# A change to a kernel

A Trainium2 kernel in raw Bass. Each change is traced through the code before it is run; then its result is given, and at the end why.

## The inputs

From the reference program:

~~~python
D_MODEL = 1024
BATCH = 1
SEQ = 512
DEPTH = 1
N_MEM = 256
GDN_HEADS = 8
GDN_DK = 128
GDN_DV = 128
GDN_KW = GDN_HEADS * GDN_DK
GDN_VW = GDN_HEADS * GDN_DV
SHORT_CONV = 4
CHUNK = 64
CONV_CH = D_MODEL
CONV_WIDTH = 31
XATTN_HEADS = 4
XATTN_HD = D_MODEL // XATTN_HEADS
D_FF = 2816
QKV_W = 2 * GDN_KW + GDN_VW
IN_SIZES = (QKV_W, GDN_VW, GDN_HEADS, GDN_HEADS, 2 * CONV_CH, 2 * D_MODEL)
IN_WIDTH = QKV_W + GDN_VW + 2 * GDN_HEADS + 2 * CONV_CH + 2 * D_MODEL
DN_ALPHA = (2 * DEPTH) ** 0.25
DN_BETA = (8 * DEPTH) ** -0.25
LN_EPS = 1e-5
RMS_EPS = 1e-6
_first_inputs = first_inputs
_narrow_inputs = first_inputs
HEAD_DIM = 64
RET_HEADS = 8
NSA_HEADS = 8
NSA_KV_HEADS = 2
NSA_GROUP = NSA_HEADS // NSA_KV_HEADS
D_RET = RET_HEADS * HEAD_DIM
D_NSA = NSA_HEADS * HEAD_DIM
D_MIX = D_RET + D_NSA
D_KV = NSA_KV_HEADS * HEAD_DIM
N_BRANCH = 3
RET_CHUNK = 128
ROPE_THETA = 10000.0
CMP_BLOCK = 32
CMP_STRIDE = 16
CMP_HIDDEN = 256
SLC_BLOCK = 64
SLC_TOPK = 16
EPS = 1e-6
def setup_inputs(seed=0):
    out = dict(first_inputs(seed))
    for name, value in second_inputs(seed + 1).items():
        if name != "x":
            out[name + "_2"] = value
    for name, value in third_inputs(seed + 2).items():
        if name != "x":
            out[name + "_3"] = value
    return out
def setup_inputs(seed=0):
    import zlib
    import numpy as np
    out = dict(_drawn_inputs(seed))
    spreads = {}
    factors = {'b_gate_3': 8.0}
    for name, (base, spread) in spreads.items():
        noise = np.random.default_rng([zlib.crc32(name.encode()), seed]).standard_normal(out[name].shape)
        drawn = base * np.exp(spread * noise) if base else spread * noise
        out[name] = __import__('jax').numpy.asarray(drawn.astype(out[name].dtype))
    for name, factor in factors.items():
        out[name] = (out[name] * factor).astype(out[name].dtype)
    return out
~~~

## The kernel

This version passes the check below. Parts that the changes do not touch are left out, as marked.

~~~python
import numpy as np
import concourse.bass as bass
from concourse import mybir
F32 = mybir.dt.float32
F32R = mybir.dt.float32r
ACT = mybir.ActivationFunctionType
ALU = mybir.AluOpType
AX = mybir.AxisListType
P = 128
T = 512
D = 1024
KC = D // P
NT = T // P
DFF = 2816
FC = DFF // P
N_MEM = 256
ALPHA = 2.0 ** 0.25
LN_EPS = 1e-5
RMS_EPS = 1e-6
NEG = -1e30
GDN_HEADS = 8
GDN_DK = 128
# ... lines 23 to 27 left out
HD = 64
# ... lines 29 to 36 left out
MLA_QK = 96
# ... lines 38 to 46 left out
FIRST_TILE, TILES = {}, {}
# ... lines 48 to 67 left out
class Signal:
    def __init__(self, sem):
        self.sem, self.base, self.pending, self.times = sem, 0, 0, 1
    def at(self, n):
        return n + self.base
    def n(self, by=1, times=1):
        self.pending += by * times
        return by
class Kernel:
    def __init__(self, nc, dram):
        self.nc, self.dram = nc, dram
        self.signals = {}
        at = (nc.sbuf_base + 63) // 64 * 64
        def place(name, shape, dt, offset):
            return nc.alloc_sbuf_tensor_at(name, shape, dt, offset=offset)
        tile = 16 * P * 4
        self.raw = place("weights_raw", [P, 2, 16, P], F32, at)
        self.whi = place("weights_hi", [P, 2, 16, P], F32R, at + 2 * tile)
        self.wlo = place("weights_lo", [P, 2, 16, P], F32R, at + 4 * tile)
        at += 6 * tile
        self.xhi = place("x_hi", [P, KC, T], F32R, at)
        self.xlo = place("x_lo", [P, KC, T], F32R, at + KC * T * 4)
        self.pair = place("pair_scratch", [P, 2 * KC, T], F32, at)
        at += 2 * KC * T * 4
        self.A = place("arena", [P, 56, T], F32, at)
# ... lines 93 to 98 stand in the diff
        self.vecs = place("vecs", [P, N_VEC], F32, at)
        at += (N_VEC * 4 + 31) // 32 * 32
        self.small = place("small", [P, 1184], F32, at)
        at += 1184 * 4
        assert at <= nc.sbuf_usable_end
        self.ps = nc.alloc_psum_tensor("psum", [P, 8, 512], F32)
    def s(self, name):
        if name not in self.signals:
            self.signals[name] = Signal(self.nc.alloc_semaphore(name))
        return self.signals[name]
    def eps(self, value):
        return self.vec("eps", {LN_EPS: 0, RMS_EPS: 1, 1.0: 2, 64 * RMS_EPS: 3}[value])
# ... lines 111 to 114 left out
    def end_block(self):
        for s in self.signals.values():
            s.base += s.pending
            s.pending = 0
# ... lines 119 to 121 left out
def tile_loop(eng, names, body, unroll=False, peeled=0):
    first, n = span(names)
    pairs = (n - peeled - 2) // 2
    done = peeled
# ... lines 126 to 134 left out
def stream_load(K, sp, name, between=None):
# ... lines 136 to 146 left out
def split_hi(K, act, g, uses, slot, times):
# ... lines 148 to 152 left out
    K.nc.scalar.activation(K.whi[:, slot, :, :], K.raw[:, slot, :, :], ACT.Copy).then_inc(K.s("hi_ready").sem, 1)
def stream_split_lo(K, pool, name, after=None, ahead=False):
# ... lines 155 to 168 left out
def stream_act(K, act, name, evac=None, unroll=False, first=None, ahead=False):
# ... lines 170 to 179 left out
def stream_dve(K, dve, name, evac, unroll=False):
    tile_loop(dve, name, lambda t, g, uses, slot, times: evac(t, g, slot, times), unroll)
def three_products(K, out, whi, wlo, xhi, xlo, start, stop):
    K.nc.tensor.matmul(out, whi, xhi, start=start, stop=False)
    K.nc.tensor.matmul(out, whi, xlo, start=False, stop=False)
    return K.nc.tensor.matmul(out, wlo, xhi, start=False, stop=stop)
def stream_pe(K, pe, name, n=T, t0=0, split=False, x=None, ready="x_split", mid=None):
    xhi, xlo = x or (K.xhi, K.xlo)
    free = [K.s("bank_free_0"), K.s("bank_free_1")]
    done = [K.s("first_done"), K.s("tile_done")]
# ... lines 190 to 202 left out
        slot = g % 2
# ... lines 204 to 208 left out
                pe.wait_ge(K.s("x_hi_done").sem, K.s("x_hi_done").at(1))
# ... lines 210 to 224 left out
def wait_bank(K, eng, g, j):
    eng.wait_ge(K.s(("first_done", "tile_done")[j]).sem, g + 1)
# ... lines 227 to 239 left out
        def _(act):
            split_hi(K, act, 0, 1, 0, 1)
            nc.scalar.nop().then_inc(K.s("bank_free_0").sem, K.s("bank_free_0").n(2))
        @block.vector
        def _(dve):
            nc.vector.nop().then_inc(K.s("bank_free_1").sem, K.s("bank_free_1").n(2))
    K.end_block()
class FirstSplit:
    def __init__(self, K):
        self.K = K
    def pool(self, pool):
        K = self.K
        pool.wait_ge(K.s("hi_ready").sem, 1)
        K.nc.gpsimd.tensor_tensor(K.wlo[:, 0, :, :], K.raw[:, 0, :, :], K.whi[:, 0, :, :].bitcast(F32),
                                  ALU.subtract).then_inc(K.s("lo_ready").sem, 1)
    def act(self, act):
        pass
    def dve(self, dve):
        for i in range(2):
            dve.wait_ge(self.K.s(f"x_in_{i}").sem, 16)
        split_chunks(self.K, dve, 0)
def split_ready(K, dve, c, unit, x, ready, n):
    hi, lo = x
    done, split = K.s("y_hi_done"), K.s("y_split")
# ... lines 264 to 268 left out
def split_chunks(K, dve, unit, n=KC, width=T, x=None, own=KC):
    s, other = K.s("x_hi_done"), K.s("x_hi_act")
    xhi, xlo = x or (K.xhi, K.xlo)
# ... lines 272 to 284 left out
            K.s("x_split").sem, K.s("x_split").n())
def cast_chunks(K, act, unit, own, width=T, x=None):
    s = K.s("x_hi_act")
    xhi, xlo = x or (K.xhi, K.xlo)
    units = unit if isinstance(unit, list) else [unit + c for c in range(KC)]
    for c in range(own, KC):
        K.nc.scalar.activation(xhi[:, c, :width], K.A[:, units[c], :width], ACT.Copy).then_inc(s.sem, s.n())
def phase_ffn_in(K, name, weight=0.5, norm=None):
    nc = K.nc
    ahead = "half" if isinstance(norm, ShiftedAffine) else False
# ... lines 295 to 298 left out
        def _(sp):
            stream_load(K, sp, name)
            if isinstance(norm, FirstSplit):
                sp.wait_ge(K.s("loaded").sem, 48)
        @block.gpsimd
        def _(pool):
            if norm:
                norm.pool(pool)
            stream_split_lo(K, pool, name, ahead=ahead)
        @block.tensor
        def _(pe):
            stream_pe(K, pe, name, split=norm is not None)
# ... lines 311 to 337 left out
def phase_ffn_out(K, name):
# ... lines 339 to 341 left out
    norm = ShiftNorm(K, first + n - 1, lambda eng, c: eng.wait_ge(s("sum_taken").sem, s("sum_taken").at(c + 1)),
# ... lines 343 to 345 left out
        def _(sp):
            stream_load(K, sp, name)
        @block.gpsimd
        def _(pool):
            stream_split_lo(K, pool, name, after=norm.pool_tile)
            norm.pool_last(pool)
        @block.scalar
        def _(act):
            stream_act(K, act, name, lambda t, g, slot, times: norm.act_tile(act, t), True)
            norm.act_last(act)
# ... lines 356 to 396 left out
class ShiftNorm:
    MEAN, VAR, FACTOR, EARLY = 4, 5, 7, 2
    def __init__(self, K, last, wait_chunk, squares, scratch, shift_bank, t0=0, alpha=ALPHA):
        self.K, self.last, self.wait_chunk, self.squares, self.t0, self.alpha = K, last, wait_chunk, squares, t0, alpha
        self.total, self.moved, self.total_sq, self.mean_sq = [scratch[:, i, :] for i in range(4)]
        self.shift = K.ps[:, shift_bank, :]
# ... lines 403 to 407 left out
    def wait_centred(self, eng, c):
# ... lines 409 to 411 left out
        else:
            self.wait_chunk(eng, c)
# ... lines 414 to 417 left out
        K, s, v = self.K, self.K.s, self.K.nc.vector
# ... lines 419 to 437 left out
    def dve_last(self, dve):
        K, s, v = self.K, self.K.s, self.K.nc.vector
        mean = K.ps[:, self.MEAN, :]
        dve.wait_ge(s("mean_ready").sem, s("mean_ready").at(1))
        v.tensor_copy(self.mean_sq, mean).then_inc(s("mean_copied").sem, s("mean_copied").n())
        dve.wait_ge(s("mean_copied").sem, s("mean_copied").at(1))
        v.tensor_tensor(self.mean_sq, self.mean_sq, mean, ALU.mult).then_inc(s("mean_squared").sem, s("mean_squared").n())
        dve.wait_ge(s("var_ready").sem, s("var_ready").at(1))
        dve.wait_ge(s("mean_squared").sem, s("mean_squared").at(1))
        v.tensor_tensor(self.mean_sq, self.mean_sq, K.ps[:, self.VAR, :], ALU.subtract).then_inc(s("var_made").sem, s("var_made").n())
        for c in range(self.EARLY):
            v.tensor_tensor(self.chunk(c), self.chunk(c), mean, ALU.subtract).then_inc(s("shifted").sem, s("shifted").n())
    def pe_mid(self, pe, t):
        K, s = self.K, self.K.s
        if t == 2:
            pe.wait_ge(s("shift_sum").sem, s("shift_sum").at(3))
            K.nc.tensor.matmul(self.shift, K.mat("mean"), self.total, start=True, stop=True).then_inc(
                s("shift_ready").sem, s("shift_ready").n())
    def pe_last(self, pe):
        K, s, mm = self.K, self.K.s, self.K.nc.tensor.matmul
# ... lines 458 to 466 left out
    def square(self, act, chunks):
        s = self.K.s
        for c in chunks:
            self.wait_centred(act, c)
            self.K.nc.scalar.activation(self.squares[:, c, :], self.chunk(c), ACT.Square).then_inc(s("squared").sem, s("squared").n())
    def act_tile(self, act, t):
        if t - self.t0 == 2:
            self.square(act, range(0, 5))
# ... lines 475 to 486 stand in the diff
            pool.wait_ge(s("squared").sem, s("squared").at(c + 1))
            if c >= 2:
# ... lines 489 to 491 left out
    def pool_tile(self, pool, t):
        if t - self.t0 == 2:
            self.add_squares(pool, range(1, 5))
        if t - self.t0 == 3:
            self.add_squares(pool, range(5, 7))
    def pool_last(self, pool):
        split_lo_half(self.K, pool, self.last + 2, 0)
def split_hi_half(K, act, g, half):
    if g >= N_TILES:
        return
    slot, rows = g % 2, slice(8 * half, 8 * half + 8)
    if not half:
        act.wait_ge(K.s(f"raw_loaded_{slot}").sem, (g // 2 + 1) * 16)
        act.wait_ge(K.s("tile_done").sem, g - 1)
    ins = K.nc.scalar.activation(K.whi[:, slot, rows, :], K.raw[:, slot, rows, :], ACT.Copy)
    if half:
        ins.then_inc(K.s("hi_ready").sem, 1)
def hi_ahead(K, act, name):
    for half in range(2):
        split_hi_half(K, act, FIRST_TILE[name] + 1, half)
def lo_ahead(K, pool, name):
    for half in range(2):
        split_lo_half(K, pool, FIRST_TILE[name] + 1, half)
def split_lo_half(K, pool, g, half):
    if g >= N_TILES:
        return
    slot, rows = g % 2, slice(8 * half, 8 * half + 8)
    pool.wait_ge(K.s("hi_ready").sem, g + 1)
    ins = K.nc.gpsimd.tensor_tensor(K.wlo[:, slot, rows, :], K.raw[:, slot, rows, :], K.whi[:, slot, rows, :].bitcast(F32),
                                    ALU.subtract)
# ... lines 522 to 554 stand in the diff
        self.banks_free = banks_free
        self.K, self.src, self.mean_bank, self.var_bank = K, src, mean_bank, var_bank
        self.wait_chunk = wait_chunk
        self.sums = scratch
# ... lines 559 to 568 left out
        K, s = self.K, self.K.s
# ... lines 570 to 581 left out
    def stats_act(self, act):
        K, s = self.K, self.K.s
# ... lines 584 to 589 left out
        K.nc.scalar.activation(K.ps[:, self.FACTOR, :], K.ps[:, self.var_bank, :], ACT.Abs_reciprocal_sqrt,
                               bias=K.eps(LN_EPS))
    def stats_dve(self, dve):
        K, s = self.K, self.K.s
        dve.wait_ge(s("mean_ready").sem, s("mean_ready").at(1))
        for c in range(KC):
            K.nc.vector.tensor_tensor(K.A[:, self.src + c, :], K.A[:, self.src + c, :], K.ps[:, self.mean_bank, :],
                                      ALU.subtract).then_inc(s("centred").sem, s("centred").n())
def split_one(K, dve, c, unit, ready, n):
    dve.wait_ge(ready.sem, ready.at(n))
    K.nc.vector.tensor_copy(K.xhi[:, c, :], K.A[:, unit, :]).then_inc(K.s("x_hi_done").sem, K.s("x_hi_done").n())
def split_lows(K, pool, first_unit, also=None):
    for c in range(KC):
        pool.wait_ge(K.s("x_hi_done").sem, K.s("x_hi_done").at(c + 1))
        if also:
            pool.wait_ge(also.sem, also.at(c + 1))
        K.nc.gpsimd.tensor_tensor(K.xlo[:, c, :], K.A[:, first_unit + c, :], K.xhi[:, c, :].bitcast(F32),
                                  ALU.subtract).then_inc(K.s("x_split").sem, K.s("x_split").n())
class Affine:
    def __init__(self, K, src, g, b, func=ACT.Identity, split=True):
        self.K, self.src, self.g, self.b, self.func, self.split = K, src, g, b, func, split
    def act(self, act):
        K, s = self.K, self.K.s
        for c in range(KC):
            act.wait_ge(s("scaled").sem, s("scaled").at(c + 1))
            x = K.A[:, self.src + c, :]
            K.nc.scalar.activation(K.xhi[:, c, :], x, self.func, bias=K.vec(self.b, c), scale=K.vec(self.g, c)).then_inc(
                s("x_hi_done").sem, s("x_hi_done").n())
            K.nc.scalar.activation(x, x, self.func, bias=K.vec(self.b, c), scale=K.vec(self.g, c)).then_inc(
                s("normed").sem, s("normed").n())
    def dve(self, dve):
        K, s = self.K, self.K.s
        for c in range(KC):
            x = K.A[:, self.src + c, :]
            K.nc.vector.tensor_tensor(x, x, K.ps[:, LayerNorm.FACTOR, :], ALU.mult).then_inc(s("scaled").sem, s("scaled").n())
    def pool(self, pool):
        split_lows(self.K, pool, self.src, self.K.s("normed"))
OWN_CASTS = 2
def phase_stream(K, label, names, pe=None, act=None, dve=None, load=None, load_next=None, pe_last=None, presplit=None, presplit_to=None, width=T,
                 norm=None, stats=None, beside=None, shift=None, ahead=False, between=None):
    with K.nc.Block() as block:
        @block.sync
        def _(sp):
            if load:
                load(sp)
            stream_load(K, sp, names, between)
            if load_next:
                load_next(sp)
# ... lines 638 to 698 left out
def free_bank(K, j):
    s = K.s(f"bank_free_{j}")
    return s.sem, s.n()
# ... lines 702 to 760 left out
    done, copied = s("long_done"), s("long_copied")
# ... lines 762 to 825 left out
        for _ in range(7 if t < 12 else 16):
# ... lines 827 to 832 left out
    def load(sp):
        sp.dma_start(K.A[:, 0:8, :], K.dram["keep_gates"][16:24].rearrange("c p n -> p c n")).then_inc(
            s("reloaded").sem, s("reloaded").n(16))
# ... lines 836 to 848 left out
    def __init__(self, K):
        self.K, self.by_token, self.a_in, self.b_in = K, K.ps[:, 6, 0:64], K.ps[:, 4, 0:32], K.ps[:, 4, 32:64]
    def f(self, at, n=32):
# ... lines 852 to 861 left out
        K = self.K
        K.nc.vector.tensor_copy(self.f(AB, 64), self.by_token).then_inc(K.s("ab_copied").sem, K.s("ab_copied").n())
    def pe_start(self, pe):
        K, s = self.K, self.K.s
# ... lines 866 to 875 left out
        K, f, by_head, link, v = self.K, self.f, self.by_head, self.link, self.K.nc.vector
# ... lines 877 to 887 left out
        K, f, link, v = self.K, self.f, self.link, self.K.nc.vector
# ... lines 889 to 896 left out
        K, f, a = self.K, self.f, self.K.nc.scalar
        done, dve_done = K.s("gates_act"), K.s("gates_dve")
# ... lines 899 to 905 left out
        K, f, a = self.K, self.f, self.K.nc.scalar
        done, dve_done = K.s("gates_act"), K.s("gates_dve")
# ... lines 908 to 911 left out
    def pe_last(self, pe):
        K = self.K
        pe.wait_ge(K.s("gates_dve").sem, K.s("gates_dve").at(6))
        K.nc.tensor.matmul(K.ps[:, 5, 0:32], K.mat("chunk_tri"), self.f(G), start=True, stop=True)
        K.nc.tensor.matmul(K.ps[:, 5, 32:64], K.mat("chunk_ones"), self.f(G), start=True, stop=True).then_inc(
            K.s("gates_pe").sem, K.s("gates_pe").n())
def phase_head_norm(K, label, items, scratch, eps=RMS_EPS, after=None, store=False, source=None):
# ... lines 919 to 926 left out
            def square(i):
                if i >= 2:
                    act.wait_ge(s("norm_sum").sem, s("norm_sum").at(i - 1))
                nc.scalar.activation(sq[:, i % 2, :], taken(i), ACT.Square).then_inc(
                    s("norm_sq").sem, s("norm_sq").n())
# ... lines 932 to 949 left out
        def _(sp):
            if after:
                after(sp)
            if store:
                sp.dma_start(K.dram["keep_yc"], K.A[:, 8:16, :]).then_inc(s("spilled").sem, s("spilled").n(16))
                sp.wait_ge(s("spilled").sem, s("spilled").at(16))
# ... lines 956 to 981 left out
    A, W = K.A, K.pair
# ... lines 983 to 1084 left out
    A, W = K.A, K.pair
# ... lines 1086 to 1090 left out
        def _(pool):
            for x, (level, h) in enumerate(items):
                if x >= 3:
                    pool.wait_ge(s("inv_lt").sem, s("inv_lt").at(x - 2))
                nc.gpsimd.tensor_tensor(tiles_of(W[:, x % 3, :]), tiles_of(A[:, MT + h, :]),
                                        over_tiles(K.mat(f"level{level}")), ALU.mult).then_inc(s("inv_mask").sem, s("inv_mask").n())
        @block.vector
        def _(dve):
            for x, (level, h) in enumerate(items):
                dve.wait_ge(s("inv_tlt").sem, s("inv_tlt").at(x + 1))
                nc.vector.tensor_tensor(A[:, UU + h, :], A[:, UU + h, :], K.ps[:, 4 + x % 2, :],
                                        ALU.subtract).then_inc(s("inv_done").sem, s("inv_done").n())
# ... lines 1103 to 1153 left out
    A, W = K.A, K.pair
# ... lines 1155 to 1195 left out
        def _(pool):
            lo_ahead(K, pool, "gdn_out")
# ... lines 1198 to 1207 left out
def phase_gdn_scan(K):
    nc, s = K.nc, K.s
    A, W = K.A, K.pair
# ... lines 1211 to 1219 left out
    def half(x, side):
        at = P * (items[x][0] % NT) + CHUNK * side
# ... lines 1222 to 1225 left out
        at = 2 * P * k + P * side
# ... lines 1227 to 1231 left out
    with nc.Block() as blk:
# ... lines 1233 to 1273 left out
        def _(act):
            squares = K.small[:, T1:T1 + 32].rearrange("p (x k) -> p x k", k=2)
            rstd = K.small[:, T1 + 32:T1 + 64].rearrange("p (x k) -> p x k", k=2)
            for x, (n, g) in enumerate(items):
# ... lines 1278 to 1283 left out
                nc.scalar.activation(rstd[:, x, :], squares[:, x, :], ACT.Abs_reciprocal_sqrt, bias=K.eps(RMS_EPS),
                                     scale=1.0 / GDN_DK).then_inc(s("scan_rstd").sem, s("scan_rstd").n())
                act.wait_ge(s("scan_rstd").sem, s("scan_rstd").at(x + 1))
                for k in range(2):
                    last = nc.scalar.activation(A[:, TT + unit(x, k), block(x)], K.ps[:, 2 + g, P * k:P * k + P], ACT.Copy,
                                                scale=rstd[:, x, k:k + 1])
                last.then_inc(s("scan_o").sem, s("scan_o").n())
        @blk.sync
        def _(sp):
            sp.dma_start(A[:, 0:8, :], K.dram["keep_gates"][0:8].rearrange("c p n -> p c n")).then_inc(
                s("reloaded").sem, s("reloaded").n(16))
        @blk.tensor
        def _(pe):
# ... lines 1297 to 1313 left out
            def output(x):
# ... lines 1315 to 1317 left out
                for k in range(2):
# ... lines 1319 to 1322 left out
                    for side, rows in enumerate(SIDES):
                        last = nc.tensor.matmul(out[side], A[rows, AT + unit(x, k), half(x, side)],
# ... lines 1325 to 1334 left out
            for y, u in enumerate(finish):
# ... lines 1336 to 1338 left out
                    pe.wait_ge(s("scan_taken").sem, s("scan_taken").at(y - 5))
                for i in range(NT):
                    t = slice(P * i, P * i + P)
# ... lines 1342 to 1350 stand in the diff
        sp.dma_start(K.A[:, 8:16, :], K.dram["keep_gates"][8:16].rearrange("c p n -> p c n")).then_inc(
            s("reloaded").sem, s("reloaded").n(16))
    def load_between(sp, t):
        if t == 1:
            sp.dma_start(K.A[:, 16:24, :], K.dram["keep_yc"]).then_inc(s("yc_back").sem, s("yc_back").n(16))
        if t == 2:
# ... lines 1357 to 1372 stand in the diff
            if t >= 4:
                c = 2 * (t - 4) + j
                shift.dve_ahead(dve, c)
                nc.vector.scalar_tensor_tensor(K.A[:, c, :], K.A[:, c, :], ALPHA, K.ps[:, 2 * slot + j, :], ALU.mult,
                                               ALU.add).then_inc(*free_bank(K, j))
                shift.dve_chunk(dve, c)
                continue
            c = 2 * t + j
            nc.vector.tensor_tensor(K.A[:, 8 + c, :], K.A[:, 8 + c, :], K.ps[:, 2 * slot + j, :],
                                    ALU.mult).then_inc(*free_bank(K, j))
            dve.wait_ge(s(f"bank_free_{j}").sem, s(f"bank_free_{j}").at(t + 1))
            if c == 0:
                dve.wait_ge(s("yc_back").sem, s("yc_back").at(16))
# ... lines 1386 to 1392 stand in the diff
                      K.A[:, 16:24, :], K.A[:, 24:28, :], 6)
    def dve(dve, t, g, slot):
        for j in range(2):
            c = 2 * t + j
            wait_bank(K, dve, g, j)
            shift.dve_ahead(dve, c)
            nc.vector.scalar_tensor_tensor(K.A[:, c, :], K.A[:, c, :], ALPHA, K.ps[:, 2 * slot + j, :], ALU.mult,
                                           ALU.add).then_inc(*free_bank(K, j))
            shift.dve_chunk(dve, c)
    phase_stream(K, "xo", "xo", dve=dve, presplit=40, shift=shift, ahead="full")
def block1_mixers(K):
# ... lines 1404 to 1406 left out
    phase_head_norm(K, "gdn_l2", [(QQ + h, "ones", GDN_DK ** -0.5) for h in range(8)] + [(KK + h, "ones", 1.0) for h in range(8)], 0, store=True)
    phase_gdn_matrices(K)
# ... lines 1409 to 1416 stand in the diff
        pe.wait_ge(K.s("lo_ready").sem, g + 1)
        whi = K.whi[:, slot, :, :].rearrange("p (j k) n -> p k j n", k=KC)
        wlo = K.wlo[:, slot, :, :].rearrange("p (j k) n -> p k j n", k=KC)
        for j in range(2):
            pe.wait_ge(free[j].sem, free[j].at(t + (t0 - 1)))
            for b in range(n_tok // 2):
# ... lines 1423 to 1429 stand in the diff
            last.then_inc(done[j].sem, 1)
    tile_loop(pe, names, body)
NMAX, SUMS, RSUM = 704, 708, 712
def phase_attention(K, label, heads, p_unit, pt_unit, load=None):
    nc, s = K.nc, K.s
    A = K.A
    groups = [(h, b) for h in range(len(heads)) for b in range(len(heads[h]["branches"]))]
    items = [(y, i) for y in range(len(groups)) for i in range(NT)]
# ... lines 1438 to 1445 left out
    def blocks(y, i):
        w = br(y)["width"](i)
# ... lines 1448 to 1452 left out
    with nc.Block() as block:
        @block.sync
        def _(sp):
            if load:
                load(sp)
# ... lines 1458 to 1501 left out
        def _(dve):
            def before(x):
# ... lines 1504 to 1506 left out
                if br(y)["bias"]:
                    cols, bias = br(y)["bias"](i)
# ... lines 1509 to 1555 left out
        def _(pool):
            lo_ahead(K, pool, "xo")
# ... lines 1558 to 1587 left out
PMAX, PSUMS, PRSUM = 728, 736, 744
# ... lines 1589 to 1591 left out
    def __init__(self, K, name, slots, take_half, gate_half=None, gate_after=2, next_name=None):
        self.next_name = next_name
        self.K, self.name, self.take_half, self.gate_half = K, name, take_half, gate_half
# ... lines 1595 to 1599 left out
    def load(self, sp):
        stream_load(self.K, sp, self.name)
# ... lines 1602 to 1606 left out
        K, s = self.K, self.K.s
        for piece, slot in enumerate(self.slots):
# ... lines 1609 to 1623 left out
        K, s = self.K, self.K.s
# ... lines 1625 to 1641 left out
def phase_attention_pairs(K, label, pairs, p_unit, pt_unit, load=None, fill=None, x_back=False, whole_units=None):
    nc, s = K.nc, K.s
    A = K.A
# ... lines 1645 to 1680 left out
        at = p_unit[1] + 2 * (x % 3)
# ... lines 1682 to 1685 left out
        at = pt_unit[1][x % 2]
# ... lines 1687 to 1694 left out
    with nc.Block() as block:
# ... lines 1696 to 1706 left out
        def _(pool):
            if fill:
                fill.lows(pool)
# ... lines 1710 to 1782 left out
        def _(dve):
            def before(x):
# ... lines 1785 to 1788 left out
                    nc.vector.tensor_tensor(out, out, br(x)["bias"], ALU.add).then_inc(step.sem, step.n())
# ... lines 1790 to 1797 left out
                if br(x)["bias"]:
                    at, bias = br(x)["bias"](i)
# ... lines 1800 to 1833 left out
            def evacuate(c):
                dve.wait_ge(s("att_pv").sem, s("att_pv").at(products(ends[c])))
                out, bank = A[:, pairs[c]["out"], :], K.ps[:, out_bank(c), :]
                if "times" in pairs[c]:
                    last = nc.vector.tensor_tensor(out, bank, pairs[c]["times"], ALU.mult)
# ... lines 1839 to 1858 left out
        def _(act):
            def exponential(x):
# ... lines 1861 to 1869 left out
                for side in range(2):
                    last = nc.scalar.activation(prob(x)[:, side, :w], K.ps[:, b + side, :w], ACT.Exp,
                                                bias=cols(PMAX, x)[:, side:side + 1],
                                                accum_out=cols(PSUMS, x)[:, side:side + 1])
                last.then_inc(s("att_exp").sem, s("att_exp").n())
            def copy(x):
# ... lines 1876 to 1878 left out
                if is_whole(x):
                    w = br(x)["width"](0)
                    nc.scalar.activation(turned(x)[:w], K.ps[:w, 4:6, :], ACT.Copy).then_inc(s("att_copied").sem, s("att_copied").n())
# ... lines 1882 to 1884 left out
                nc.scalar.activation(turned(x)[:w, :, :P * len(bl)], K.ps[:w, 4:6, :P * len(bl)],
                                     ACT.Copy).then_inc(s("att_copied").sem, s("att_copied").n())
# ... lines 1887 to 1896 left out
    K.end_block()
def copy_evac(K, unit_of, scale=1.0, func=ACT.Copy, bias=None):
    def act(act, t, g, slot):
        for j in range(2):
            c = 2 * t + j
            unit, f, sc, b = unit_of(c)
            wait_bank(K, act, g, j)
            kw = {"bias": b} if b is not None else {}
            K.nc.scalar.activation(unit, K.ps[:, 2 * slot + j, :unit.shape[-1]], f, scale=sc, **kw).then_inc(*free_bank(K, j))
    return act
# ... lines 1907 to 1921 stand in the diff
            "out": [(slice(0, P), 40 + 2 * h), (slice(0, P), 41 + 2 * h)],
            "branches": [{
                "scores": lambda i, h=h: [(A[:, 32 + 2 * h + d, P * i:P * i + P], A[:, 16 + 2 * h + d, :]) for d in range(2)],
                "width": lambda i: N_MEM, "bias": None, "gate": None, "mask": None, "causal": False,
# ... lines 1926 to 1932 left out
def phase_mla_norms(K):
    nc, s = K.nc, K.s
    sq = K.pair
    with nc.Block() as block:
        @block.sync
        def _(sp):
            sp.dma_start(sq[:, 8:13, :], K.dram["mla_w"]).then_inc(s("reloaded").sem, s("reloaded").n(16))
            sp.wait_ge(s("reloaded").sem, s("reloaded").at(16))
        @block.scalar
        def _(act):
            for c in range(3):
                nc.scalar.activation(sq[:, c, :], K.A[:, 20 + c, :], ACT.Square).then_inc(s("squared").sem, s("squared").n())
            for i in range(2):
                act.wait_ge(s("var_ready").sem, s("var_ready").at(i + 1))
                nc.scalar.activation(sq[:, 3 + i, :], K.ps[:, 4 + i, :], ACT.Abs_reciprocal_sqrt,
                                     bias=K.eps(RMS_EPS)).then_inc(s("rstd_ready").sem, s("rstd_ready").n())
# ... lines 1949 to 1957 left out
        def _(dve):
            for c in range(3):
                dve.wait_ge(s("rstd_ready").sem, s("rstd_ready").at(1 + c // 2))
                gain = K.vec("mla_q", c) if c < 2 else K.vec("mla_kv")
                nc.vector.scalar_tensor_tensor(K.A[:, 20 + c, :], K.A[:, 20 + c, :], gain, sq[:, 3 + c // 2, :],
                                               ALU.mult, ALU.mult)
    K.end_block()
def phase_rope(K, label, chunks, matrix, cos, sin, scratch, load=None, rows=P, copies=None):
    nc, s = K.nc, K.s
    A, W = K.A, scratch
    def wait_added(eng, x):
        eng.wait_ge(s("rope_added").sem, s("rope_added").at(x + 1))
    with nc.Block() as block:
        @block.sync
        def _(sp):
            if load:
                load(sp)
        @block.tensor
        def _(pe):
            for x, c in enumerate(chunks):
                if x >= 2:
                    pe.wait_ge(s("rope_sin").sem, s("rope_sin").at(x - 1))
                nc.tensor.matmul(K.ps[:rows, x % 2, :], K.mat(matrix)[:rows, :rows], A[:rows, c, :], start=True, stop=True).then_inc(
                    s("rope_turned").sem, s("rope_turned").n())
# ... lines 1982 to 2003 left out
        def _(act):
            if copies:
                wait_added(act, 0)
                copies(act)
# ... lines 2008 to 2012 left out
        def _(dve):
            ShiftedAffine(K, "ln4_g", "ln4_b", split=False).dve(dve)
# ... lines 2015 to 2023 left out
        def _(pe):
            for c in range(KC):
                pe.wait_ge(s("squared").sem, s("squared").at(c + 1))
                last = nc.tensor.matmul(K.ps[:, 5, :], K.mat("mean"), K.pair[:, c, :], start=c == 0, stop=c == KC - 1)
            last.then_inc(s("var_ready").sem, s("var_ready").n())
    K.end_block()
class Rms2:
    def __init__(self, K):
        self.K = K
    def act(self, act):
        K, s = self.K, self.K.s
        for c in range(KC):
            act.wait_ge(s("scaled").sem, s("scaled").at(c + 1))
            K.nc.scalar.activation(K.xhi[:, c, :], K.A[:, 8 + c, :], ACT.Copy).then_inc(s("x_hi_done").sem, s("x_hi_done").n())
    def dve(self, dve):
        K, s = self.K, self.K.s
        for c in range(KC):
            K.nc.vector.scalar_tensor_tensor(K.A[:, 8 + c, :], K.A[:, c, :], K.vec("norm_2", c),
                                             K.ps[:, LayerNorm.FACTOR, :], ALU.mult, ALU.mult).then_inc(
                s("scaled").sem, s("scaled").n())
    def pool(self, pool):
        split_lows(self.K, pool, 8)
def phase_in_2(K):
    nc, s = K.nc, K.s
    A = K.A
# ... lines 2049 to 2059 left out
    def act(act, t, g, slot):
        for j in range(2):
            wait_bank(K, act, g, j)
            bank = K.ps[:, 2 * slot + j, :]
            scale = 1.0
            if t in (4, 5):
                out = A[:, 24 + 2 * j:26 + 2 * j, 256 * (t - 4):256 * (t - 4) + 256]
                bank = bank.rearrange("p (b n) -> p b n", n=256)
# ... lines 2068 to 2092 left out
    at = 0
# ... lines 2094 to 2100 left out
    A, W = K.A, K.A[:, 48:52, :]
# ... lines 2102 to 2108 left out
        at = (W2K, W2V)[kind] + HD * m
        return K.small[:, at:at + HD]
    def hid(kind, m, g):
        at = HID + 128 * kind + 64 * m + 32 * g
# ... lines 2113 to 2115 left out
        def _(sp):
            for part in range(1, 4):
                load_w1(K, sp, part, w1_units(K, part))
# ... lines 2119 to 2200 left out
    A = K.A
# ... lines 2202 to 2245 left out
        def _(act):
            for c in range(HEADS // 2):
                act.wait_ge(s("ret_o").sem, s("ret_o").at(4 * c + 4))
                nc.scalar.activation(A[:, 8 + c, :], K.ps[:, 6 + c % 2, :], ACT.Copy).then_inc(s("ret_out").sem, s("ret_out").n())
# ... lines 2250 to 2252 left out
    A = K.A
# ... lines 2254 to 2266 left out
    def load(sp):
        sp.dma_start(masks[:, 0:384], K.dram["masks_2"]).then_inc(s("reloaded").sem, s("reloaded").n(16))
# ... lines 2269 to 2281 left out
            "width": lambda i: N_CMP, "gate": tile_gates(c), "whole": True, "bias": each_tile(0), "mask": each_tile(128),
# ... lines 2283 to 2311 left out
    A, W = K.A, K.pair
# ... lines 2313 to 2316 left out
        def _(sp):
            sp.dma_start(A[:, 52:54, :], K.dram["rope_3"]).then_inc(s("reloaded").sem, s("reloaded").n(16))
# ... lines 2319 to 2335 left out
        def _(pool):
            lo_ahead(K, pool, "branches_3")
# ... lines 2338 to 2349 left out
    A = K.A
    y = K.rounded[44], K.rounded[12]
    shift = ShiftNorm(K, FIRST_TILE["out_3"] + 3, lambda eng, c: eng.wait_ge(s(f"bank_free_{c % 2}").sem, s(f"bank_free_{c % 2}").at(c // 2 + 1)),
                      K.pair[:, 0:8, :], K.pair[:, 8:12, :], 6, 4)
# ... lines 2354 to 2364 left out
                        pe.wait_ge(K.s("x_split").sem, K.s("x_split").at(c + 1))
# ... lines 2366 to 2373 left out
            dve.wait_ge(s("x_split").sem, s("x_split").at(KC))
# ... lines 2375 to 2394 left out
    def act(act, t, g, slot):
        if t >= 4:
            return
        for c in range(24 + 4 * t, 28 + 4 * t):
            nc.scalar.activation(A[:, c, :], A[:, c, :], ACT.Sigmoid).then_inc(s("gate_ready").sem, s("gate_ready").n())
# ... lines 2400 to 2403 left out
    A = K.A
    names = ["out_2", "qk_3", "v_3", "rest_3"]
    mixed = K.rounded[24], K.rounded[32]
    def pe(pe):
        stream_pe(K, pe, "out_2", split=True, x=mixed)
        stream_pe(K, pe, "qk_3", t0=4, split=True, ready="y_split")
        stream_pe_tokens(K, pe, "v_3", t0=8)
        stream_pe(K, pe, "rest_3", t0=10)
# ... lines 2412 to 2436 left out
        sp.wait_ge(s("y_split").sem, s("y_split").at(KC))
# ... lines 2438 to 2474 left out
    K = Kernel(nc, dram)
# ... lines 2476 to 2484 left out
    last = ShiftedAffine(K, "ln2_g_3", "ln2_b_3", split=False)
    with nc.Block() as block:
        @block.vector
        def _(dve):
            last.dve(dve)
        @block.scalar
        def _(act):
            last.act(act)
        @block.sync
        def _(sp):
            for c in range(KC):
                sp.wait_ge(K.s("normed").sem, K.s("normed").at(c + 1))
                sp.dma_start(dram["out"][:, c, :], K.A[:, c, :]).then_inc(K.s("stored").sem, 16)
            sp.wait_ge(K.s("stored").sem, 16 * KC)
# ... lines 2499 to 2567 left out
    for name, half, off, group in (("rope64", 32, 0, 64), ("rope32", 8, 0, 16)):
# ... lines 2569 to 2577 left out
def kernel(**inputs):
# ... lines 2579 to 2634 left out
    dram = {k: nc.dram_tensor("in_" + k, v.shape, F32, kind="ExternalInput").ap() for k, v in arrays.items()}
    dram["out"] = nc.dram_tensor("out_t", (P, KC, T), F32, kind="ExternalOutput").ap()
    dram["keep_x"] = nc.dram_tensor("keep_x", (P, KC, T), F32, kind="Internal").ap()
    dram["keep_yc"] = nc.dram_tensor("keep_yc", (P, KC, T), F32, kind="Internal").ap()
    dram["keep_gates"] = nc.dram_tensor("keep_gates", (24, P, T), F32, kind="Internal").ap()
# ... lines 2640 to 2643 left out
~~~

## The check

Each version is built for the chip and then run in the instruction-level simulator with its race detector on. The run must end, and the outputs must be finite and agree with the reference within bounds. A version can fail by a data race, a semaphore race, a deadlock, NaN or inf, wrong values, a read of memory that it has not written, or a refusal by the build. The simulator fills memory that was never written with NaN and refuses most reads of bytes that still belong to an earlier tile. The race detector takes semaphore waits and drains, with what follows from them, as order. Queue order serves between TensorE's matmuls and transposes, except in the row-tile case below; on another engine it does not order a compute instruction's write after an earlier compute instruction's read, whatever the distance. It also counts as data races, when nothing orders them, two engines on one PSUM bank and 32-partition quadrant, reads included; two matmuls from different row tiles of one tiling mode into one bank and quadrant; and two Pool instructions in which different Q7 cores both read or both write the same 16 partitions, the cores being counted from each operand's start partition. A wait on an engine's compute instruction covers its earlier compute instructions. Most reads of SBUF or PSUM bytes last written under another tensor's name are refused, padding included.

## Change 1, to the kernel above

~~~diff
--- before.py
+++ after.py
@@ -93,6 +93,8 @@
         self.hhi = place("h_hi", [P, FC, T], F32R, at + 8 * T * 4)
         self.hlo = place("h_lo", [P, FC, T], F32R, at + (8 + FC) * T * 4)
         self.rounded = {u: place(f"rounded_{u}", [P, KC, T], F32R, at + u * T * 4) for u in (12, 24, 32, 36, 44)}
+        self.mem_hi = place("memory_hi", [P, KC, N_MEM], F32R, at + 44 * T * 4)
+        self.mem_lo = place("memory_lo", [P, KC, N_MEM], F32R, at + 8 * T * 4)
         at += 56 * T * 4
         self.mats = place("mats", [P, len(MATRICES), P], F32, at)
         at += len(MATRICES) * P * 4
@@ -475,12 +477,15 @@
         if t - self.t0 == 3:
             self.square(act, range(5, 7))
     def act_last(self, act):
+        split_hi_half(self.K, act, self.last + 2, 0)
+        self.square(act, [7])
+        split_hi_half(self.K, act, self.last + 2, 1)
+        self.root(act)
+    def root(self, act):
         K, s = self.K, self.K.s
-        split_hi_half(K, act, self.last + 2, 0)
-        self.square(act, [7])
-        split_hi_half(K, act, self.last + 2, 1)
         act.wait_ge(s("var_made").sem, s("var_made").at(1))
-        K.nc.scalar.activation(K.ps[:, self.FACTOR, :], self.mean_sq, ACT.Abs_reciprocal_sqrt, bias=K.eps(LN_EPS), scale=-1.0)
+        K.nc.scalar.activation(K.ps[:, self.FACTOR, :], self.mean_sq, ACT.Abs_reciprocal_sqrt, bias=K.eps(LN_EPS), scale=-1.0).then_inc(
+            s("root_made").sem, s("root_made").n())
     def add_squares(self, pool, chunks):
         s = self.K.s
         for c in chunks:
@@ -522,33 +527,38 @@
     if half:
         ins.then_inc(K.s("lo_ready").sem, 1)
 class ShiftedAffine:
-    def __init__(self, K, g, b, split=True):
+    def __init__(self, K, g, b, split=True, hi="x_hi_done", done="x_split"):
+        self.hi, self.done = hi, done
         self.K, self.g, self.b, self.split = K, g, b, split
-    def act(self, act):
+    def act(self, act, chunks=range(KC)):
         K, s = self.K, self.K.s
-        for c in range(KC):
+        for c in chunks:
             act.wait_ge(s("scaled").sem, s("scaled").at(c + 1))
             x, kw = K.A[:, c, :], {"bias": K.vec(self.b, c), "scale": K.vec(self.g, c)}
             if self.split:
-                K.nc.scalar.activation(K.xhi[:, c, :], x, ACT.Identity, **kw).then_inc(s("x_hi_done").sem, s("x_hi_done").n())
+                K.nc.scalar.activation(K.xhi[:, c, :], x, ACT.Identity, **kw).then_inc(s(self.hi).sem, s(self.hi).n())
             K.nc.scalar.activation(x, x, ACT.Identity, **kw).then_inc(s("normed").sem, s("normed").n())
-    def dve(self, dve):
+    def dve(self, dve, same_block=False):
         K, s, v, early = self.K, self.K.s, self.K.nc.vector, ShiftNorm.EARLY
+        if same_block:
+            dve.wait_ge(s("root_made").sem, s("root_made").at(1))
         for c in range(KC):
             x = K.A[:, c, :]
-            if c >= early:
+            if same_block:
+                dve.wait_ge(s("shifted").sem, s("shifted").at(c + 1))
+            elif c >= early:
                 dve.wait_ge(s("shifted").sem, s("shifted").at(c - early + 1))
             v.tensor_tensor(x, x, K.ps[:, ShiftNorm.FACTOR, :], ALU.mult).then_inc(s("scaled").sem, s("scaled").n())
             if c + early < KC:
                 x = K.A[:, c + early, :]
                 v.tensor_tensor(x, x, K.ps[:, ShiftNorm.MEAN, :], ALU.subtract).then_inc(s("shifted").sem, s("shifted").n())
-    def pool(self, pool):
+    def pool(self, pool, chunks=range(KC)):
         K, s = self.K, self.K.s
-        for c in range(KC):
-            pool.wait_ge(s("x_hi_done").sem, s("x_hi_done").at(c + 1))
+        for c in chunks:
+            pool.wait_ge(s(self.hi).sem, s(self.hi).at(c + 1))
             pool.wait_ge(s("normed").sem, s("normed").at(c + 1))
             K.nc.gpsimd.tensor_tensor(K.xlo[:, c, :], K.A[:, c, :], K.xhi[:, c, :].bitcast(F32), ALU.subtract).then_inc(
-                s("x_split").sem, s("x_split").n())
+                s(self.done).sem, s(self.done).n())
 class LayerNorm:
     FACTOR = 7
     def __init__(self, K, src, wait_chunk, scratch, mean_bank=4, var_bank=5, banks_free=None):
@@ -1342,9 +1352,13 @@
                     last = nc.tensor.transpose(K.ps[:, TURNED[y % 6], t], A[:, TT + u, t], K.mat("ident"))
                 last.then_inc(s("scan_turned").sem, s("scan_turned").n())
     K.end_block()
-def phase_gdn_mix(K):
+def phase_mix_memory(K):
     nc, s = K.nc, K.s
+    A = K.A
+    names = ["gdn_out", "mix_out", "xk", "xv", "xq"]
     y = K.rounded[36], K.rounded[24]
+    memory = K.mem_hi, K.mem_lo
+    norm = ShiftedAffine(K, "ln2_g", "ln2_b", hi="q_hi_done", done="q_split")
     shift = ShiftNorm(K, FIRST_TILE["mix_out"] + 3, lambda eng, c: eng.wait_ge(s(f"bank_free_{c % 2}").sem, s(f"bank_free_{c % 2}").at(c // 2 + 5)),
                       K.pair[:, 0:8, :], K.pair[:, 8:12, :], 6, 4)
     def load(sp):
@@ -1357,16 +1371,53 @@
             sp.dma_start(K.A[:, 0:8, :], K.dram["keep_x"]).then_inc(s("x_back").sem, s("x_back").n(16))
         if t == 3:
             sp.dma_start(K.A[:, 48:56, 0:N_MEM], K.dram["mem_t"]).then_inc(s("mem_in").sem, 16)
-    def load_next(sp):
-        sp.wait_ge(s("mem_in").sem, 16)
     def pe(pe):
         stream_pe(K, pe, "gdn_out", split=True)
         stream_pe(K, pe, "mix_out", t0=4, split=True, x=y, ready="y_split", mid=shift.pe_mid)
+        pe.wait_ge(s("mem_split").sem, s("mem_split").at(KC))
+        stream_pe(K, pe, "xk", n=N_MEM, t0=8, x=memory, mid=lambda eng, t: shift.pe_last(eng) if t == 0 else None)
+        stream_pe_tokens(K, pe, "xv", 2, t0=12, x=memory)
+        stream_pe(K, pe, "xq", t0=16, split=True, ready="q_split")
+    def split_memory(dve):
+        dve.wait_ge(s("mem_in").sem, 16)
+        for c in range(KC):
+            nc.vector.tensor_copy(K.mem_hi[:, c, :], A[:, 48 + c, :N_MEM]).then_inc(s("mem_hi_done").sem, s("mem_hi_done").n())
+        for c in range(KC):
+            dve.wait_ge(s("mem_hi_done").sem, s("mem_hi_done").at(c + 1))
+            nc.vector.tensor_tensor(K.mem_lo[:, c, :], A[:, 48 + c, :N_MEM], K.mem_hi[:, c, :].bitcast(F32), ALU.subtract).then_inc(
+                s("mem_split").sem, s("mem_split").n())
+    def act(act, t, g, slot):
+        if t < 8:
+            shift.act_tile(act, t)
+            return
+        if t == 8:
+            shift.square(act, [7])
+            shift.root(act)
+        for j in range(2):
+            wait_bank(K, act, g, j)
+            bank, c = K.ps[:, 2 * slot + j, :], 2 * (t % 4) + j
+            if t < 12:
+                out, bank, scale = A[:, 16 + c, :N_MEM], bank[:, :N_MEM], 1.0
+            elif t < 16:
+                out, bank, scale = A[:, 24 + 2 * j + t % 4 // 2, 256 * (t % 2):256 * (t % 2) + 256], bank[:, :256], 1.0
+            else:
+                out, scale = A[:, 32 + c, :], 1 / 16
+            nc.scalar.activation(out, bank, ACT.Copy, scale=scale).then_inc(*free_bank(K, j))
+        if 9 <= t < 13:
+            norm.act(act, range(2 * (t - 9), 2 * (t - 9) + 2))
+    def pool(pool, t):
+        shift.pool_tile(pool, t)
+        if t >= 10 and t < 16:
+            norm.pool(pool, [t - 10] if t < 14 else [2 * t - 24, 2 * t - 23])
     def dve(dve, t, g, slot):
         if t == 0:
             dve.wait_ge(s("reloaded").sem, s("reloaded").at(16))
             dve.wait_ge(s("x_split").sem, s("x_split").at(KC))
+        if t >= 8:
+            return
         if t == 4:
+            dve.wait_ge(s("y_split").sem, s("y_split").at(KC))
+            split_memory(dve)
             dve.wait_ge(s("x_back").sem, s("x_back").at(16))
         for j in range(2):
             wait_bank(K, dve, g, j)
@@ -1386,7 +1437,28 @@
             nc.vector.tensor_tensor(K.A[:, 8 + c, :], K.A[:, 8 + c, :], K.A[:, 16 + c, :], ALU.add).then_inc(
                 s("y_ready").sem, s("y_ready").n())
             split_ready(K, dve, c, 8 + c, y, s("y_ready"), c + 1)
-    phase_stream(K, "gdn_mix", ["gdn_out", "mix_out"], pe=pe, dve=dve, load=load, between=load_between, load_next=load_next, presplit=24, shift=shift, ahead="full")
+    with nc.Block() as block:
+        @block.sync
+        def _(sp):
+            load(sp)
+            stream_load(K, sp, names, load_between)
+        @block.gpsimd
+        def _(eng):
+            stream_split_lo(K, eng, names, pool, "full")
+        @block.tensor
+        def _(eng):
+            pe(eng)
+        @block.scalar
+        def _(eng):
+            stream_act(K, eng, names, lambda t, g, slot, times: act(eng, t, g, slot), True,
+                       lambda: cast_chunks(K, eng, 24, OWN_CASTS), "full")
+        @block.vector
+        def _(eng):
+            split_chunks(K, eng, 24, own=OWN_CASTS)
+            stream_dve(K, eng, names, lambda t, g, slot, times: dve(eng, t, g, slot), True)
+            shift.dve_last(eng)
+            norm.dve(eng, True)
+    K.end_block()
 def phase_xo(K):
     nc, s = K.nc, K.s
     shift = ShiftNorm(K, FIRST_TILE["xo"] + 3, lambda eng, c: eng.wait_ge(s(f"bank_free_{c % 2}").sem, s(f"bank_free_{c % 2}").at(c // 2 + 1)),
@@ -1409,8 +1481,9 @@
     phase_gdn_inverse(K)
     phase_gdn_tokens(K)
     phase_gdn_scan(K)
-    phase_gdn_mix(K)
-def stream_pe_tokens(K, pe, names, n_tok=NT, t0=0):
+    phase_mix_memory(K)
+def stream_pe_tokens(K, pe, names, n_tok=NT, t0=0, x=None):
+    xhi, xlo = x or (K.xhi, K.xlo)
     free = [K.s("bank_free_0"), K.s("bank_free_1")]
     done = [K.s("first_done"), K.s("tile_done")]
     def body(t, g, uses, slot, times):
@@ -1423,7 +1496,7 @@
                 tok = slice(P * (n_tok // 2 * j + b), P * (n_tok // 2 * j + b) + P)
                 out = K.ps[:, 2 * slot + j, 256 * b:256 * b + 256].rearrange("p (j n) -> p j n", n=P)
                 for k in range(KC):
-                    hi, lo = K.xhi[:, k, tok], K.xlo[:, k, tok]
+                    hi, lo = xhi[:, k, tok], xlo[:, k, tok]
                     K.nc.tensor.matmul(out, hi, whi[:, k], start=k == 0, stop=False)
                     K.nc.tensor.matmul(out, hi, wlo[:, k], start=False, stop=False)
                     last = K.nc.tensor.matmul(out, lo, whi[:, k], start=False, stop=k == KC - 1)
@@ -1907,15 +1980,6 @@
 def block1_memory(K):
     nc, s = K.nc, K.s
     A = K.A
-    phase_stream(K, "xk", "xk", ahead="half", presplit=48, width=N_MEM, pe=lambda pe: stream_pe(K, pe, "xk", n=N_MEM, split=True),
-                 act=copy_evac(K, lambda c: (A[:, 16 + c, :N_MEM], ACT.Copy, 1.0, None)))
-    def take_v(act, t, g, slot):
-        for j in range(2):
-            wait_bank(K, act, g, j)
-            nc.scalar.activation(A[:, 24 + 2 * j + t // 2, 256 * (t % 2):256 * (t % 2) + 256],
-                                 K.ps[:, 2 * slot + j, :256], ACT.Copy).then_inc(*free_bank(K, j))
-    phase_stream(K, "xv", "xv", pe=lambda pe: stream_pe_tokens(K, pe, "xv", 2), act=take_v)
-    phase_stream(K, "xq", "xq", norm=ShiftedAffine(K, "ln2_g", "ln2_b"), act=copy_evac(K, lambda c: (A[:, 32 + c, :], ACT.Copy, 1 / 16, None)))
     heads = []
     for h in range(XATTN_HEADS):
         heads.append({
~~~

### Trace

1. Hunks in order.
 - `mem_hi` is placed over arena units 44 on and `mem_lo` over units 8 on, each 8·256·4 = 8192 bytes, which is 4 units (44–47 and 8–11).
 - `act_last` is split, and `root` now increments `root_made`.
 - `ShiftedAffine` takes the names `hi` and `done`, chunk ranges and `same_block`.
 - `phase_gdn_mix` becomes `phase_mix_memory`: five weights, 20 tiles, one block, with tile banks 0–3 and norm banks 4–7.
 - `stream_pe_tokens` takes `x`.
 - The three phases in `block1_memory` go.

2. Are the memory bytes free when written? At t == 4 the DVE waits `y_split` at KC, waits `mem_in` 16, then writes `mem_hi` and `mem_lo`. Units 8–11 held the y sums. Their readers are the splits of y, counted by `y_split`, and the copies to y's parts finish with them. Units 36–43 are y hi, 24–31 y lo and 48–55 the memory, so units 44–47 are unused in this block. The PE waits `mem_split` at 8 before xk, and `mem_lo` chunk c waits `mem_hi_done` c+1. Each part is written under its own name before it is read.

3. The dropped waits. The old `load_next` made SP wait `mem_in`; the DVE now waits it before the only reads of units 48–55. The removed `act_last` and `pool_last` calls pre-split tile last+2, which is now an interior tile of the stream. The removed block ends also ordered xk, xv and xq; steps 4 to 9 cover what replaces them.

4. `bank_free_j` changes its incrementing engine: the DVE for tiles 0–7, ACT for 8–19. PE tile 9 waits at(8), meant for tile 7. Could seven DVE increments plus ACT's tile 8 meet it? PE tile 8's first half waited only at(7), so that half may finish while the DVE still holds tile 7. But at t == 8 ACT runs `shift.root(act)` before its evacuation, and that waits `var_made`. The DVE issues that increment in `dve_last`, after all its tiles, and a wait covers earlier instructions of that engine. All eight DVE increments therefore precede ACT's first. Totals per bank are 8 + 12 = 20.

5. Does `root` close a cycle? It needs `var_made`, then `var_ready`, then `pe_last`, which the PE runs as `mid` in xk at t == 0. `pe_last` lies in lines left out; it presumably needs all squares. ACT does `square(act, [7])` before `root`. That square waits on tile 7's evacuation (`c // 2 + 5` = 8), which the DVE does without tile 8. DVE trips with t >= 8 return, so `dve_last` is reached. The place of `mid` in the tile and the place of the hi split in `stream_act` are left out. `hi_ahead` splits FIRST_TILE + 1, and `split_hi_half` for g waits `tile_done` g − 1. If a trip t splits tile t+1, ACT's trip 8 needs only tile 7, and no cycle forms. The printed lines show no contrary order.

6. `pair_scratch` has the same offset as `x_hi`, with its upper half over `x_lo`. Squares are in pair 0–7 and scratch in pair 8–11, while the norm now writes xhi and xlo in the same block. First trip, t = 9: ACT waits `scaled` 1, then writes xhi 0 over square 0. `scaled` follows the DVE's waits on `root_made` and `var_ready`, and `var_ready` follows the PE's sums and the Pool additions feeding them. So the readers of the squares are finished. Pool writes xlo 3 over `mean_sq`, last read by ACT in `root`; Pool waits `q_hi_done`, an ACT increment issued later, which covers that read. `total` and `total_sq` end before `var_ready`. The old readers of xhi, gdn_out tiles 0–3, precede the tiles ACT has waited on.

7. `same_block` counts. `dve_last` gives `shifted` 2, and `norm.dve` at chunk c waits c+1 and then shifts chunk c+2. Chunk 0 waits 1, chunk 5 waits 6 and shifts chunk 7, and chunk 7 waits 8. Bank 7 is read after `root_made`, bank 4 after `mean_ready`. The remaining tiles touch only banks 0–3, so the tiles and the norm share no bank here.

8. The Pool and the xq tiles. ACT normalises chunks 0,1 at t = 9, through 6,7 at t = 12. Pool takes chunk 0 at t = 10, 3 at t = 13, 4,5 at t = 14 and 6,7 at t = 15. Chunk 7 needs ACT trip 12, hence PE tile 12, whose low part Pool issued earlier. `q_split` reaches 8 before tile 16 ends. Could xq start on the old `x_hi_done` count instead? The call passes `ready="q_split"`; the branch around the `x_hi_done` wait is left out, but mix_out uses the same form with `y_split`. The printed lines do not show a premature start.

9. Outputs. Tiles 8–11 write units 16–23, which held yc; the DVE's reads of it precede `mem_split`, which the PE waited on. Tiles 12–15 write units 24–27 over y lo, last read by PE tile 7. The index `2 * j + t % 4 // 2` equals the old one. Tiles 16–19 write units 32–39 over part of y hi, likewise spent. The memory parts at 8–11 and 44–47 are untouched while xk and xv read them.

10. Operands. Memory chunks are F32R with 256 columns; tokens 0–127 and 128–255 are in range for `n_tok` 2. Five new semaphore names are small against the 256 on the core, of which some are reserved, though the current count cannot be formed. `mid` is called with a trip number as before, and `pool(pool, t)` fits the `after` slot that `pool_tile` used.

11. Weighing. The riskiest new access is the xhi and xlo write over the live norm scratch, closed by the `root_made` and `scaled` waits. Next is the `bank_free` handover, closed by `var_made` in `root`. The remaining doubt is a hang or an early xq read through lines left out. The forecast is a pass.

Verdict before the run: it passes the check (chance of passing: 75 in 100).

### Result

The version passed the check. It also gave the right result on a Trainium2 chip.

## Why change 1 passed

A near version failed with a data race:

~~~text
RaceCondition: Single-core race (core 0)
READ(arena_55) without proper synchronization with prior op WRITE(arena_55) which is DVE instruction #753, but this READ is only synchronized with DVE instructions through #751.
Prior Instruction I-7752 : DVE TensorTensor out=[dt.float32@arena_55_set:[[28672, 128], [1, 512]]] in=[dt.float32@arena_55_set:[[28672, 128], [1, 512]], dt.float32@psum_set+2048:[[4096, 128], [1, 512]]] op=AluOpType.subtract  update:S[shifted]++1
[cut]
~~~

From that version to this one (the hunks that bear on the fault; 4 others are left out):

~~~diff
--- before.py
+++ after.py
@@ -485,5 +485,6 @@
         K, s = self.K, self.K.s
         act.wait_ge(s("var_made").sem, s("var_made").at(1))
-        K.nc.scalar.activation(K.ps[:, self.FACTOR, :], self.mean_sq, ACT.Abs_reciprocal_sqrt, bias=K.eps(LN_EPS), scale=-1.0)
+        K.nc.scalar.activation(K.ps[:, self.FACTOR, :], self.mean_sq, ACT.Abs_reciprocal_sqrt, bias=K.eps(LN_EPS), scale=-1.0).then_inc(
+            s("root_made").sem, s("root_made").n())
     def add_squares(self, pool, chunks):
         s = self.K.s
@@ -535,11 +537,15 @@
             x, kw = K.A[:, c, :], {"bias": K.vec(self.b, c), "scale": K.vec(self.g, c)}
             if self.split:
-                K.nc.scalar.activation(K.xhi[:, c, :], x, ACT.Identity, **kw).then_inc(s("x_hi_done").sem, s("x_hi_done").n())
+                K.nc.scalar.activation(K.xhi[:, c, :], x, ACT.Identity, **kw).then_inc(s(self.hi).sem, s(self.hi).n())
             K.nc.scalar.activation(x, x, ACT.Identity, **kw).then_inc(s("normed").sem, s("normed").n())
-    def dve(self, dve):
+    def dve(self, dve, same_block=False):
         K, s, v, early = self.K, self.K.s, self.K.nc.vector, ShiftNorm.EARLY
+        if same_block:
+            dve.wait_ge(s("root_made").sem, s("root_made").at(1))
         for c in range(KC):
             x = K.A[:, c, :]
-            if c >= early:
+            if same_block:
+                dve.wait_ge(s("shifted").sem, s("shifted").at(c + 1))
+            elif c >= early:
                 dve.wait_ge(s("shifted").sem, s("shifted").at(c - early + 1))
             v.tensor_tensor(x, x, K.ps[:, ShiftNorm.FACTOR, :], ALU.mult).then_inc(s("scaled").sem, s("scaled").n())
@@ -1452,5 +1458,5 @@
             stream_dve(K, eng, names, lambda t, g, slot, times: dve(eng, t, g, slot), True)
             shift.dve_last(eng)
-            norm.dve(eng)
+            norm.dve(eng, True)
     K.end_block()
 def phase_xo(K):
~~~

The easiest break was the normalisation now following its own statistics in one block. `dve_last` ends with two subtractions, chunks 0 and 1, and `norm.dve` multiplies chunk 0 at once. Where the passing kernel splits these between blocks, the block boundary likely orders them, and `elif c >= early` needs no wait for chunks 0 and 1. Here `dve.wait_ge(s("shifted").sem, s("shifted").at(c + 1))` supplies it: chunk 0 waits 1, chunk 7 waits 8.

The near version called `norm.dve(eng)` without it. Its message names I-7752, DVE #753, a subtraction of bank 4 (offset 2048) from the chunk at offset 0, updating `shifted`. The reader is not printed; it is likely the chunk 0 multiply on the same engine, since "through #751" fits `mean_squared`, the last DVE increment that the DVE waited on there.

The deciding rule comes from the check: waits count as order, queue order on the DVE does not. The Trainium skill's VectorE page agrees that its DRAIN does not make a same-engine read-after-write safe, but adds that one intervening DVE op removed the staleness it measured. The chunk 1 subtraction stands between here, so harm on a chip from this pair is unclear (not run).

The `root_made` wait closes a further gap: ACT writes bank 7 in `root`, and the multiply reads it. The message does not show that one.

The trace in hindsight. Step 7 decided it, with "waits c+1" run from chunk 0 to chunk 7; the counts recompute, and `root_made` before the bank 7 read is right. It did not say that same-engine queue order would be insufficient, and step 11 ranked the `x_hi` and `x_lo` writes as riskier than the read that the near version shows failing. Steps 5 and 8 rested on left-out lines: `pe_last`, the place of `mid`, the split order in `stream_act`, and the branch around the `x_hi_done` wait. The pass settles the doubts of a hang or an early xq read for the version that was run.

To carry over. When a producer and consumer phase on VectorE are merged into one block, recount each semaphore wait that relied on the block boundary: here the two early `shifted` increments move into the same block, so chunk c must wait c + 1, and the ScalarE result needs its own wait.
